# A change to a kernel

A Trainium2 kernel in raw Bass. Each change is traced through the code before it is run; then its result is given, and at the end why.

## The inputs

From the reference program:

~~~python
D_MODEL = 1024
BATCH = 1
SEQ = 1024
DEPTH = 1
MEM_LEN = 256
RW_HEADS = 8
RW_HEAD_DIM = 64
RW_WIDTH = RW_HEADS * RW_HEAD_DIM
DECAY_LORA = 64
AAA_LORA = 64
GATE_LORA = 128
RW_COLS = 3 * RW_WIDTH + DECAY_LORA + AAA_LORA + GATE_LORA
GN_EPS = 64e-5
ML_HEADS = 4
ML_HEAD_DIM = 128
ML_WIDTH = ML_HEADS * ML_HEAD_DIM
ML_CONV = 4
ML_CHUNK = 64
ML_COLS = 4 * ML_WIDTH + 2 * ML_HEADS
ML_NORM_EPS = 1e-6
IN_COLS = RW_COLS + ML_COLS + 2 * D_MODEL
D_FF = 2816
FFN_HALF = 0.5
XA_HEADS = 4
XA_HEAD_DIM = D_MODEL // XA_HEADS
NORM_EPS = 1e-5
kernel_name = "hybrid_rwkv7_mlstm_macaron_memxattn"
~~~

The reference program's inputs, by name, type and shape:

~~~text
x: float32 [1, 1024, 1024]
mem: float32 [1, 256, 1024]
ffn1_norm: float32 [1, 1024]
ffn1_w_gate: float32 [1, 1024, 2816]
ffn1_w_up: float32 [1, 1024, 2816]
ffn1_w_down: float32 [1, 2816, 1024]
mix_norm: float32 [1, 1024]
w_in: float32 [1, 1024, 5896]
rw_mu: float32 [1, 1792]
rw_w0: float32 [1, 512]
rw_w2: float32 [1, 64, 512]
rw_a0: float32 [1, 512]
rw_a2: float32 [1, 64, 512]
rw_g2: float32 [1, 128, 512]
rw_k_k: float32 [1, 512]
rw_k_a: float32 [1, 512]
rw_r_k: float32 [1, 8, 64]
rw_gn_w: float32 [1, 512]
rw_gn_b: float32 [1, 512]
ml_conv_w: float32 [1, 4, 1024]
ml_conv_b: float32 [1, 1024]
ml_i_b: float32 [1, 4]
ml_f_b: float32 [1, 4]
ml_norm: float32 [1, 512]
w_up_rw: float32 [1, 512, 1024]
w_up_ml: float32 [1, 512, 1024]
w_out: float32 [1, 1024, 1024]
xa_norm: float32 [1, 1024]
mem_norm: float32 [1, 1024]
xa_wq: float32 [1, 1024, 1024]
xa_wkv: float32 [1, 1024, 2048]
xa_wo: float32 [1, 1024, 1024]
ffn2_norm: float32 [1, 1024]
ffn2_w_gate: float32 [1, 1024, 2816]
ffn2_w_up: float32 [1, 1024, 2816]
ffn2_w_down: float32 [1, 2816, 1024]
final_norm: float32 [1024]
~~~

## The kernel

This version passes the check below. Parts that the changes do not touch are left out, as marked.

~~~python
from contextlib import ExitStack, nullcontext
import numpy as np
import concourse.bass as bass
from concourse import mybir
P = 128
D = 1024
T = 1024
KD = D // P
HALF = 512
NHALF = T // HALF
MEM = 256
FF = 2816
FFC = FF // P
FF_PARTS = (8, 8, 6)
SEG = 128
NSEG = T // SEG
NH = 8
HD = 64
# ... lines 19 to 59 left out
        self.sem, self.names, self.n = sem, names, len(names)
# ... lines 61 to 90 left out
def layer_kernel(nc, a, out):
    ctx = ExitStack()
    sems = {}
    def sem(name):
        if name not in sems:
            sems[name] = ctx.enter_context(nc.semaphore(name))
        return sems[name]
# ... lines 98 to 109 left out
    top = {}
    def place(group, after, name, shape, dt=F32):
        at = top.get(group, top[after] if after else base)
        size = int(np.prod(shape[1:])) * 4
        top[group] = at + (size + 63) // 64 * 64
        assert top[group] <= end, (group, name, top[group] - end)
        return nc.alloc_sbuf_tensor_at(name, shape, dt, offset=at)
# ... lines 117 to 122 left out
    raw = place("common", "small", "raw", [P, 2, KD * P])
    whi = place("common", "small", "whi", [P, 2, KD * P], F32R)
    wlo = place("common", "small", "wlo", [P, 2, KD * P], F32R)
# ... lines 126 to 137 left out
        at = top[first] + byte
        assert at + int(np.prod(shape[1:])) * 4 <= edge
        return nc.alloc_sbuf_tensor_at(name, shape, dt, offset=at)
    ROW = 4 * T
    nt_a, nms_a = inside("x", 6 * ROW, "nt_a", [P, T]), inside("x", 7 * ROW, "nms_a", [P, T])
    nrm = nc.alloc_sbuf_tensor_at("nrm", [P, T], F32, offset=top["x"] + 9 * ROW)
    dead = base + 4 * C_LOW
    nt_b = nc.alloc_sbuf_tensor_at("nt_b", [P, T], F32, offset=dead)
    nms_b = nc.alloc_sbuf_tensor_at("nms_b", [P, T], F32, offset=dead + ROW)
    assert dead + 2 * ROW <= base + 4 * NCONST
# ... lines 148 to 165 left out
    levels_at = top["mix"]
    Wr = mix("Wr", (P, NH, SEG), F32R)
    Qr = nc.alloc_sbuf_tensor_at("Qr", [P, NH, SEG], F32R, offset=levels_at)
    cum = nc.alloc_sbuf_tensor_at("cum", [P, RC, DEC], F32, offset=levels_at)
    masked_at = top["mix"]
    AL = mix("AL", (P, 2, NH, SEG), F32R)
    ksq, ssc, rinv, nw = (nc.alloc_sbuf_tensor_at(n, [P, RC, SEG], F32, offset=masked_at + k * 4 * RC * SEG)
# ... lines 173 to 180 left out
    gtoks = nc.alloc_sbuf_tensor_at("gtoks", [P, NSEG * MH], F32, offset=(base + 4 * C_SEL + 31) // 32 * 32)
# ... lines 182 to 184 left out
    CN = mix("CN", (P, 2, MH, SEG))
    ifr, brow, nrow, mrow, arow, erow, grow = (
        nc.alloc_sbuf_tensor_at(n, [MH, T], F32, offset=top["x"] + k * ROW)
        for k, n in enumerate(("ifr", "brow", "nrow", "mrow", "arow", "erow", "grow")))
    assert top["proj"] <= top["x"]
    top["fill"] = top["mix"]
    hq = place("fill", None, "hq", [P, HROWS, HALF], F32R)
    assert top["fill"] >= top["x"] + 10 * ROW
    gw = place("fill", None, "gw", [P, 2, 2, KD * P], F32R)
    ev = place("fill", None, "ev", [P, 2, HALF])
    graw = nc.alloc_sbuf_tensor_at("graw", [P, 2, KD * P], F32, offset=top["x"] + 7 * ROW)
    assert top["fill"] <= edge, top["fill"] - edge
# ... lines 197 to 201 left out
    h_at = top["common"] - 2 * KD * ROW
    def in_h(byte, name, shape, dt=F32):
        assert byte + int(np.prod(shape[1:])) * 4 <= 2 * KD * ROW
        return nc.alloc_sbuf_tensor_at(name, shape, dt, offset=h_at + byte)
    KB = 1024
    qT = in_h(0, "qT", [P, KD, T])
    kTx = in_h(32 * KB, "kTx", [P, KD, MEM])
    vx = in_h(40 * KB, "vx", [P, 2, D])
    memhi = in_h(48 * KB, "memhi", [P, KD, MEM], F32R)
    memlo = in_h(56 * KB, "memlo", [P, KD, MEM], F32R)
    qs = in_h(48 * KB, "qs", [P, KD, SEG])
# ... lines 213 to 218 stand in the diff
    memr = nc.alloc_sbuf_tensor_at("memr", [P, 3, MEM], F32, offset=dead + 4 * KB)
    G = [nc.alloc_psum_tensor(f"G{n}", [P, NHALF, HALF], F32) for n in range(4)]
    def flat(ap):
        return ap.rearrange("p a b -> p (a b)")
    def con(col, n=P, rows=P):
        return cst[0:rows, col:col + n]
# ... lines 225 to 229 left out
    credit = 64
    consts_in = sem("consts_in")
    x_in = sem("x_in")
    xc_in = [sem(f"xc_in{n}") for n in range(KD)]
    vec_in = sem("vec_in")
    nr_made = sem("nr_made")
    f_silu = sem("f_silu")
    f_scaled = sem("f_scaled")
    xr_in = sem("xr_in")
# ... lines 239 to 244 stand in the diff
    act_free = sem("act_free")
    dve_free = sem("dve_free")
    phase_end = sem("phase_end")
    dve_seq = sem("dve_seq")
    act_seq = sem("act_seq")
# ... lines 250 to 303 left out
    for f in (1, 2):
        if f == 2:
            stream += [(["rw_in"], PLAIN, 8, 0), (["rw_in"], RW_UNITS - PLAIN, 8, PLAIN), (["ml_in"], 2 * MH, 8, 0),
                       (["if_in"], 1, 8, 0), (["ml_in"], MH, 8, 2 * MH), (["ml_in"], MH, 8, 3 * MH), (["up"], KD, 8, 0), (["w_out"], KD, 8, 0), (["wq"], KD, 8, 0),
                       (["wkv"], 2 * KD, 8, 0), (["wo"], KD, 8, 0)]
        first = 0
        for part, c_ in enumerate(FF_PARTS):
            stream.append(([f"wg{f}", f"wu{f}"], c_, 8, first))
            stream.append(([f"wd{f}_{part}"], KD, c_, 0))
# ... lines 313 to 322 left out
    class Count:
# ... lines 324 to 326 left out
        def advance(self, unit=0, act=0, dve=0, a=0, z=0, norm=0, norms=0):
            self.unit += unit
            self.act += act
            self.dve += dve
            self.a += a
            self.z += z
            self.norm += norm
            self.norms += norms
# ... lines 335 to 340 left out
    def pipelined(eng, iteration, ahead=None):
# ... lines 342 to 347 left out
        else:
            iteration(0, True, False)
            with eng.Fori(1, NSEG) as i:
                iteration(i, True, True)
        iteration(NSEG, False, True)
    def bank_act(n):
        return G[n % 2]
# ... lines 355 to 357 left out
    def _(sp):
        def segment(ap, i):
            return ap.rearrange("u p t -> p u t")[:, :, bass.ds(i * SEG, SEG)]
        def decays(i):
            for n, dst in enumerate((argb, Eb, nmb)):
                src = rows_d[n][:, bass.ds(i * SEG, SEG)].partition_broadcast(P)
                sp.dma_start(dst[:], src).then_inc(bc_in, 16)
        def gate_weights(f):
            k = f % 2
            sp.dma_start(gw[:, k].rearrange("p s c -> p (s c)").bitcast(F32), gw_d[f % GATES]).then_inc(gw_in[k], 16)
        def tokens(h):
            sp.dma_start(hq[:].rearrange("p n t -> p (n t)").bitcast(F32), h_d[h]).then_inc(hq_in, 16)
        def segment_io(i):
            more = i < NSEG - 1
            for r in range(PER_SEG):
                f = i * PER_SEG + r
                sp.wait_ge(fill_made, f + 1)
                if f + 2 < GATES * NHALF:
                    gate_weights(f + 2)
                sp.wait_ge(ev_made, f + 2)
# ... lines 378 to 380 left out
                sp.dma_start(gates_u[f % GATES][:, h * HALF:(h + 1) * HALF], ev[:, r % 2]).then_inc(ev_out[r % 2], 16)
                if r == 0 and more:
                    sp.wait_ge(*f_dve.at("Mu", i))
                    sp.dma_start(zs[:], segment(zrw_d, i + 1)).then_inc(zs_in, 16)
                    sp.wait_ge(*m_dve.at("qe", i))
                    sp.dma_start(zm[:, 0:3 * MH], segment(zml_d[0:3 * MH], i + 1)).then_inc(zm_in, 16)
            sp.wait_ge(*m_pool.at("y3", i))
            sp.dma_start(segment(y_d[RC:KD], i), myo[:]).then_inc(ym_out, 16)
            if more:
                decays(i + 1)
                sp.dma_start(zm[:, 3 * MH:], segment(zml_d[3 * MH:], i + 1)).then_inc(zo_in, 16)
            if i * PER_SEG + PER_SEG == GATES:
                sp.wait_ge(hq_in, 2 * 16)
                sp.sem_inc(hq_ok, NSEG // 2)
        def mixers_io():
            sp.wait_ge(phase_end, 3 * MIX_FREE)
            sp.dma_start(zs[:], segment(zrw_d, 0)).then_inc(zs_in, 16)
            sp.wait_ge(rows_out, 3 * 16)
            decays(0)
            sp.dma_start(zm[:, 0:3 * MH], segment(zml_d[0:3 * MH], 0)).then_inc(zm_in, 16)
            sp.wait_ge(h_out, (2 * NHALF + 1) * 16)
            tokens(0)
            for k in range(2):
                sp.wait_ge(gw_out[k], (GATES // 2 + 1) * 16)
                gate_weights(k)
            sp.dma_start(zm[:, 3 * MH:], segment(zml_d[3 * MH:], 0)).then_inc(zo_in, 16)
            sp.wait_ge(hq_in, 16)
            sp.sem_inc(hq_ok, NSEG // 2)
            for i in range(NSEG):
                segment_io(i)
            sp.wait_ge(phase_end, 3 * MIX_DONE)
        for k in range(2):
            sp.sem_inc(gw_out[k], 16)
            sp.sem_inc(ev_out[k], 16)
        for names, n, tiles, first, u0 in runs():
            w, m = tiles * P, len(names)
            def load(k, name, idx, u):
                sp.wait_ge(split_made, u + (credit - 1))
                sp.dma_start(raw[:, k, 0:w], a[name][idx]).then_inc(raw_in[k], 16)
            def store_split(k, g):
                sp.wait_ge(gate_split, g * 2 + 6)
# ... lines 422 to 427 stand in the diff
                for r in range(rounds):
                    for j, name in enumerate(names):
                        o = r * m + j
                        load((u0 + o) % 2, name, i * rounds + (r + first), i * (rounds * m) + (u0 + o))
                    if stage is not None:
                        g = i * rounds + (r + stage)
                        if peeled and r == 0:
                            sp.wait_ge(nrm_made, 1)
                        sp.wait_ge(gate_split, g * 2 + 2)
                        sp.dma_start(graw[:, r], a["gates_in"][g]).then_inc(graw_in[r], 16)
                        if not (peeled and r == 0):
                            store_split(1 - r, g - 1)
            if stage == 0:
                body(0, True)
                with sp.Fori(1, n // rounds) as i:
                    body(i, False)
            else:
                with loop(sp, n // rounds) as i:
# ... lines 446 to 449 left out
    def _(pool):
        pool.sem_inc(split_made, credit)
        pool.sem_inc(hi_made, credit)
# ... lines 453 to 455 left out
        tt = nc.gpsimd.tensor_tensor
        def copies(col):
            return con(col).unsqueeze(1).to_broadcast([P, NH, P])
        def ahead(i):
# ... lines 460 to 462 left out
            tt(ksq[:], kk[:], kk[:], ALU.mult).then_inc(*l_pool.sig("sq"))
        def iteration(i, front, back, more=True):
# ... lines 465 to 491 left out
            pool.wait_ge(*m_act.at("D", i))
# ... lines 493 to 495 left out
            tt(Tr[:], copies(C_ID), AL[:, 0].bitcast(F32), ALU.subtract).then_inc(*F.sig("T0"))
# ... lines 497 to 511 left out
            tt(Uf[:], copies(C_ID), Ur[:].bitcast(F32), ALU.subtract).then_inc(*F.sig("IU"))
            if more:
                ahead(i + 1)
            pool.wait_ge(*m_dve.at("y1", i))
            tt(hm[:], hm[:], vbc("ml_norm", SEG), ALU.mult).then_inc(*M.sig("y2"))
            pool.wait_ge(*M.at("y2", i))
            pool.wait_ge(ym_out, i * 16 + 16)
            pool.wait_ge(zo_in, i * 16 + 16)
# ... lines 520 to 527 stand in the diff
                nc.gpsimd.tensor_tensor(whi[:, k, 0:w], raw[:, k, 0:w], zero[:].to_broadcast([P, w]),
                                        ALU.add).then_inc(hi_made, 1)
                pool.wait_ge(hi_made, u + (credit + 1))
                nc.gpsimd.tensor_tensor(wlo[:, k, 0:w], raw[:, k, 0:w], whi[:, k, 0:w].bitcast(F32),
                                        ALU.subtract).then_inc(split_made, 1)
            def gate_split_unit(k, g, turn):
# ... lines 534 to 537 left out
                tt(gw[:, k, 1], graw[:, k], gw[:, k, 0].bitcast(F32), ALU.subtract).then_inc(gate_split, 1)
            if names == ["up"]:
                pool.wait_ge(phase_end, 3 * MIX_READY)
                pipelined(pool, iteration, ahead)
            stage = staged.get((names[0], first))
            rounds = 2 if total > 1 else 1
# ... lines 544 to 550 stand in the diff
    def _(pe):
        c = Count()
        pe.sem_inc(unit_used, credit)
        for s in PE_STEPS:
            pe.sem_inc(s.sem, s.n)
        def tile3(dst, k, t, hi, lo, start, stop):
            wh, wl = whi[:, k, t * P:(t + 1) * P], wlo[:, k, t * P:(t + 1) * P]
            nc.tensor.matmul(dst, wh, hi, start=start, stop=False)
            nc.tensor.matmul(dst, wh, lo, start=False, stop=False)
            return nc.tensor.matmul(dst, wl, hi, start=False, stop=stop)
        def product(bank, k, tiles, hi, lo, chunk_ready=None):
            if chunk_ready:
                for n, t in enumerate(tiles):
                    chunk_ready(t)
                    for h in range(NHALF):
                        cols = slice(h * HALF, (h + 1) * HALF)
                        last = tile3(bank[:, h, :], k, t, hi[:, n, cols], lo[:, n, cols], n == 0, n == len(tiles) - 1)
                return last
            for h in range(NHALF):
                cols = slice(h * HALF, (h + 1) * HALF)
                for n, t in enumerate(tiles):
                    last = tile3(bank[:, h, :], k, t, hi[:, n, cols], lo[:, n, cols], n == 0, n == len(tiles) - 1)
            return last
        def unit_ready(u):
            pe.wait_ge(split_made, u + (credit + 1))
        def act_bank(n):
            pe.wait_ge(act_free, n + (credit - 1))
        def dve_bank(n):
            pe.wait_ge(dve_free, n + (credit - 1))
        def pairs(n, first, body):
            if first:
                body(0, True)
                with pe.Fori(1, n // 2) as i:
# ... lines 584 to 587 left out
        def gemm(n, by, tiles=8, hi=hhi, lo=hlo, chunk_ready=None, after_first=None):
            count = c.act if by == "act" else c.dve
            def body(i, first):
                for r in range(min(n, 2)):
                    (act_bank if by == "act" else dve_bank)(i * 2 + (count + r))
                    unit_ready(i * 2 + (c.unit + r))
                    bank = (bank_act if by == "act" else bank_dve)(count + r)
                    product(bank, (c.unit + r) % 2, range(tiles), hi, lo,
                            chunk_ready if first and r == 0 else None).then_inc(unit_used, 1)
# ... lines 597 to 599 left out
            c.advance(unit=n, act=n if by == "act" else 0, dve=n if by == "dve" else 0)
        def norm(acc, width):
            c.sq += 4
            c.norms += 1
            pe.wait_ge(*nsq_dve.at("add1", c.sq - 1))
            pe.wait_ge(consts_in, CONSTS * 16)
            dve_bank(c.dve)
            cols = min(width, HALF)
            for h in range(width // cols):
                last = nc.tensor.matmul(bank_dve(c.dve)[:, h, 0:cols], con(C_ONES), acc[:, h * cols:(h + 1) * cols],
# ... lines 610 to 614 left out
        def ffn(nt):
            for part, n in enumerate(FF_PARTS):
                def body(i, first):
                    for r in range(2):
                        act_bank(i * 2 + (c.act + r))
                        unit_ready(i * 4 + (c.unit + 2 * r))
                        product(bank_act(c.act + r), (c.unit + 2 * r) % 2, range(KD), hhi, hlo,
                                norm_chunk if first and r == 0 else None).then_inc(unit_used, 1)
# ... lines 623 to 627 left out
                        product(bank_dve(c.dve + r), (c.unit + 2 * r + 1) % 2, range(KD), hhi,
                                hlo).then_inc(unit_used, 1)
# ... lines 630 to 643 left out
        def iteration(i, front, back, more=True):
# ... lines 645 to 680 left out
            if front:
                gates(3)
                pe.wait_ge(*f_act.at("Zc", i - 1))
                pe.wait_ge(*l_pool.at("sq", i))
# ... lines 685 to 765 left out
            for n in range(1, LEVELS):
# ... lines 767 to 786 left out
                if n == 3:
                    pe.wait_ge(*m_act.at("aden", i))
                    for h in range(MH):
                        dst = m0[:, h * SEG:(h + 1) * SEG]
                        nc.tensor.matmul(dst, mvtok[:, h, :], Pb[:, h, :], start=True, stop=False)
                        last = nc.tensor.matmul(dst, CN[:, 0, h, :], qe[:, h, :], start=False, stop=True)
# ... lines 793 to 820 left out
            for n, e, r, rows in heads:
                last = nc.tensor.matmul(g2[rows, 1, r * P:(r + 1) * P], atok[:, r, rows], Uf[:, n, :],
                                        start=True, stop=True)
            last.then_inc(*F.sig("Wst"))
            for n, e, r, rows in heads:
                last = nc.tensor.matmul(g0[:, 0, n * HD:(n + 1) * HD], Bm[:, n, :], vtok[:, r, rows],
# ... lines 827 to 839 left out
        def merge():
            def output_chunk(t):
                pe.wait_ge(*sp_dve.at(f"l{t % 2}", t // 2))
            def body(i, first):
                for r in range(2):
                    for n in range(2):
                        if r == 0:
                            dve_bank(i * 2 + (c.dve + n))
                        else:
                            act_bank(i * 2 + (c.act + n))
                        if n == 0:
                            unit_ready(i * 2 + (c.unit + r))
                        bank = bank_dve(c.dve + n) if r == 0 else bank_act(c.act + n)
                        last = product(bank, (c.unit + r) % 2, range(n * RC, (n + 1) * RC),
                                       yhi[:, n * RC:(n + 1) * RC, :], ylo[:, n * RC:(n + 1) * RC, :],
                                       output_chunk if first and r == 0 else None)
                    last.then_inc(unit_used, 1)
# ... lines 857 to 882 stand in the diff
            if back:
                pe.wait_ge(*xp_dve.at("p", j))
                for h in range(XH):
                    for m in range(2):
                        last = nc.tensor.transpose(flat(g1[:])[:, (2 * h + m) * P:(2 * h + m + 1) * P],
                                                   px[:, h, m * P:(m + 1) * P], con(C_ID))
                last.then_inc(*xo_pe.sig("T"))
            if front:
                pe.wait_ge(*xp_act.at("e", i - 1))
                pe.wait_ge(*xp_act.at("q", i))
                for h in range(XH):
                    for n in range(2):
                        last = nc.tensor.matmul(flat(g0[:])[:, h * MEM:(h + 1) * MEM], qs[:, 2 * h + n, :],
                                                kTx[:, 2 * h + n, :], start=n == 0, stop=n == 1)
                last.then_inc(*xp_pe.sig("S"))
            if back:
                pe.wait_ge(*xo_act.at("pt", j))
                pe.wait_ge(*xo_dve.at("lo", j - 1))
                for n in range(KD):
                    for m in range(2):
                        last = nc.tensor.matmul(flat(g2[:])[:, n * P:(n + 1) * P], vx[:, m, n * P:(n + 1) * P],
                                                pxt[:, n // 2, m, :], start=m == 0, stop=m == 1)
                last.then_inc(*xo_pe.sig("O"))
        ffn(nt_a[:])
# ... lines 907 to 911 left out
        act_bank(c.act)
        pe.wait_ge(rows_made, 1)
        for n in range(NSEG):
            last = nc.tensor.matmul(bank_act(c.act)[:, 0, n * MH:(n + 1) * MH], grow[:, n * SEG:(n + 1) * SEG],
# ... lines 916 to 928 left out
        norm(memr[:, 2, :], MEM)
# ... lines 930 to 936 left out
        ffn(nt_b[:])
        norm(nt_b[:], T)
    @block.scalar
    def _(act):
        c = Count()
        act.sem_inc(act_free, credit)
# ... lines 943 to 947 left out
        def park_tokens():
            act.wait_ge(*nh_dve.at("l1", c.norm - 1))
            for q in range(NHALF):
                for n, src in enumerate((hhi, hlo)):
                    dst = h_d[q][:, n * KD * HALF:(n + 1) * KD * HALF].rearrange("p (k t) -> p k t", k=KD)
                    act.dma_start(dst, src[:, :, q * HALF:(q + 1) * HALF].bitcast(F32)).then_inc(h_out, 16)
# ... lines 954 to 958 left out
        def output_ready(u):
            act.wait_ge(unit_used, u + (credit + 1))
        def split_chunks(gain, hi, ready, park=False):
            for k in range(KD):
# ... lines 963 to 966 left out
                if gain:
                    activation(hi[:, k, :], x_, ACT.Copy, scale=v1(gain, k)).then_inc(*nh_act.sig(f"c{k % 2}"))
                act.wait_ge(*nsq_dve.at(f"add{k % 2}", c.sq + k // 2 - 1))
                activation(nsq[:, k % 2, :], x_, ACT.Square).then_inc(*nsq_act.sig(f"sq{k % 2}"))
            c.sq += 4
            c.norm += 4 if gain else 0
        def residual(gain, hi, park=False):
            def ready(k):
                act.wait_ge(dve_free, c.dve + k + 1 + credit)
# ... lines 976 to 985 left out
        def mem_norm():
            for k in range(KD):
                act.wait_ge(*nsq_dve.at(f"add{k % 2}", c.sq + k // 2 - 1))
                activation(memq[:, k % 2, :], memx[:, k, :], ACT.Square).then_inc(*nsq_act.sig(f"sq{k % 2}"))
            c.sq += 4
            norm_root(memr[:, 0, :], memr[:, 1, :])
            for k in range(KD):
                act.wait_ge(*mh_dve.at(f"h{k % 2}", k // 2))
                activation(memhi[:, k, :], memh[:, k % 2, :], ACT.Copy).then_inc(*mh_act.sig(f"c{k % 2}"))
        def ffn(gain, hi, nms, park=False):
            norm_root(nms, nrx[:])
            for n in FF_PARTS:
                with loop(act, n // 2) as i:
                    for r in range(2):
                        act.wait_ge(act_free, i * 2 + (c.act + r + 1 + credit))
                        activation(s0[:], s0[:], ACT.Silu).then_inc(f_silu, 1)
                        act.wait_ge(dve_free, i * 2 + (c.dve + r + 1 + credit))
                        activation(ahi[:, i * 2 + r, :], s1[:], ACT.Copy).then_inc(a_hi, 1)
# ... lines 1004 to 1007 left out
        def store_z(dst, r, turn):
            act.dma_start(dst, po[:, r, :]).then_inc(z_out[r], 16)
# ... lines 1010 to 1017 left out
        def project_ml():
# ... lines 1019 to 1027 left out
            act.wait_ge(act_free, c.act + credit)
            act.dma_start(ifr[:], ifs[0:MH, :]).then_inc(x_in, 16)
            act.dma_start(grow[:], ifs[MH:2 * MH, :]).then_inc(x_in, 16)
            for i in range(MH // 2):
                for r in range(2):
                    act.wait_ge(act_free, i * 2 + (c.act + r + 1 + credit))
# ... lines 1034 to 1037 left out
            with act.Fori(0, MH // 2) as i:
                for r in range(2):
                    act.wait_ge(act_free, i * 2 + (c.act + r + 1 + credit))
# ... lines 1041 to 1048 left out
            activation(gtoks[:], bank_act(c.act)[:, 0, 0:NSEG * MH], ACT.Copy).then_inc(gtoks_made, 1)
            act.sem_inc(act_free, 1)
# ... lines 1051 to 1056 left out
        def store_output(j):
            act.wait_ge(*b_pool.at("y4", j))
            act.dma_start(y_d[0:RC].rearrange("r p t -> p r t")[:, :, bass.ds(j * SEG, SEG)], yo[:]).then_inc(yr_out, 16)
        def ahead_gate(i):
            activation(gsig[:], zs[:, 13, :], ACT.Tanh, scale=0.5).then_inc(*l_act.sig("gt"))
        def ahead(i, gate=True):
            act.wait_ge(zs_in, i * 16 + 16)
            activation(lora[0:HD, :], zs[0:HD, 12, :], ACT.Tanh).then_inc(*l_act.sig("th"))
            activation(lora[HD:P, :], zs[HD:P, 12, :], ACT.Copy).then_inc(*l_act.sig("ad"))
# ... lines 1066 to 1076 left out
        def iteration(i, front, back, more=True):
# ... lines 1078 to 1080 left out
            if front:
                log_exp_tables()
                activation(gtok[:], gtoks[:, bass.ds(i * MH, MH)], ACT.Copy).then_inc(*M.sig("gtok"))
# ... lines 1084 to 1091 left out
            if back:
# ... lines 1093 to 1097 left out
                for e in range(2):
                    rows = slice(e * HD, (e + 1) * HD)
                    activation(flat(Ys[rows]), g2[rows, e, :], ACT.Copy).then_inc(*B.sig(f"Y{e}"))
            if front:
                act.wait_ge(*m_pe.at("kT", i))
                activation(flat(mktok[:]), m0, ACT.Copy).then_inc(*M.sig("ktok"))
# ... lines 1104 to 1106 left out
                for name, dst, src in (("a", atok, g0[:, 0, :]), ("v", vtok, g1[:, 1, :]), ("b", btok, g0[:, 1, :]),
# ... lines 1108 to 1111 left out
                    activation(flat(dst[:]), src, ACT.Copy).then_inc(*F.sig(f"{name}tok"))
                act.wait_ge(*m_pe.at("vT", i))
                activation(flat(mvtok[:]), m0, ACT.Copy).then_inc(*M.sig("vtok"))
# ... lines 1115 to 1118 left out
                last.then_inc(*M.sig("D"))
# ... lines 1120 to 1127 left out
            for n in range(1, LEVELS):
                act.wait_ge(*f_pe.at(f"W{n}", i))
                activation(flat(Wr[:]), flat(g1[:]), ACT.Copy).then_inc(*F.sig(f"Wc{n}"))
                if n > 1:
                    act.wait_ge(*f_pe.at(f"V{n - 1}", i))
                    activation(flat(Tr[:]), flat(g2[:]), ACT.Copy).then_inc(*F.sig(f"Tc{n - 1}"))
# ... lines 1134 to 1143 left out
            activation(flat(Tr[:]), flat(g2[:]), ACT.Copy).then_inc(*F.sig(f"Tc{LEVELS - 1}"))
# ... lines 1145 to 1147 left out
            activation(flat(W1m[:]), g2[:, 1, :], ACT.Copy).then_inc(*F.sig("W1c"))
            act.wait_ge(*f_pe.at("Z", i))
            activation(flat(Zm[:]), g0[:, 0, :], ACT.Copy).then_inc(*F.sig("Zc"))
# ... lines 1151 to 1153 left out
            activation(flat(gout[:]), g2[:, 0, :], ACT.Copy).then_inc(*F.sig("gev"))
# ... lines 1155 to 1164 left out
        def split_load(src, hi):
            with act.Fori(0, KD // 2) as i:
                for r in range(2):
                    act.wait_ge(*sp_dve.at(f"l{r}", i + (c.split - 1)))
                    act.dma_start(ysg[:, r, :], src[i * 2 + r]).then_inc(sp_in[r], 16)
                for r in range(2):
                    act.wait_ge(sp_in[r], (i + (c.split + 1)) * 16)
                    activation(hi[:, i * 2 + r, :], ysg[:, r, :], ACT.Copy).then_inc(*sp_act.sig(f"c{r}"))
            c.split += 4
        def merge():
# ... lines 1175 to 1181 left out
            def chunks(i, more):
                for r in range(2):
                    act.wait_ge(sg_in[r], i * 32 + 32)
                    activation(sg[:, r], sg[:, r], ACT.Sigmoid).then_inc(*mg_act.sig(f"s{r}"))
                    act.wait_ge(*mg_dve.at(f"mo{r}", i))
                    activation(hhi[:, i * 2 + r, :], mo[:, r, :], ACT.Copy).then_inc(*mg_act.sig(f"h{r}"))
                    if more:
                        load_gates(i + 1, r)
            with act.Fori(0, KD // 2 - 1) as i:
# ... lines 1191 to 1208 stand in the diff
            if front:
                act.wait_ge(*xp_pe.at("S", i - 1))
                activation(qs[:], qT[:, :, bass.ds(i * SEG, SEG)], ACT.Copy).then_inc(*xp_act.sig("q"))
            if back:
                act.wait_ge(*xo_pe.at("T", j))
                activation(pxt[:].rearrange("p h m t -> p (h m t)"), flat(g1[:]), ACT.Copy).then_inc(*xo_act.sig("pt"))
            if front:
                act.wait_ge(*xp_dve.at("nmx", i))
                for h in range(XH):
                    last = activation(sx[:, h, :], flat(g0[:])[:, h * MEM:(h + 1) * MEM], ACT.Exp, scale=XA_SCALE,
                                      bias=mx[:, XH + h:XH + h + 1], accum_out=mx[:, 2 * XH + h:2 * XH + h + 1])
                last.then_inc(*xp_act.sig("e"))
            if back:
                act.wait_ge(*xo_pe.at("O", j))
                activation(ahi[:, :, bass.ds(j * SEG, SEG)], flat(g2[:]).rearrange("p (k t) -> p k t", k=KD),
                           ACT.Copy).then_inc(*xo_act.sig("hi"))
# ... lines 1225 to 1227 left out
        for dst, src in const_loads:
            act.dma_start(dst, src).then_inc(consts_in, 16)
# ... lines 1230 to 1233 left out
        ffn("mix_norm", hhi, nms_a[:], park=True)
# ... lines 1235 to 1249 left out
        act.wait_ge(unit_used, c.unit + credit)
        for k in range(KD):
            act.dma_start(xT[:, k, :], x_park[:, k, :]).then_inc(xc_in[k], 16)
        residual("xa_norm", ahi)
        norm_root(nms_b[:], nrx[:])
        act.wait_ge(nr_made, 1)
        act.dma_start(memx[:], a["mem"]).then_inc(x_in, 16)
# ... lines 1257 to 1262 stand in the diff
        pipelined(act, attend)
        barrier(act, c)
        residual("ffn2_norm", hhi)
        ffn(None, None, nms_b[:])
        norm_root(nms_b[:], nrx[:])
        for k in range(KD):
# ... lines 1269 to 1272 left out
    def _(dve):
        c = Count()
        dve.sem_inc(dve_free, credit)
# ... lines 1276 to 1279 left out
        tt, ts, stt = nc.vector.tensor_tensor, nc.vector.tensor_scalar, nc.vector.scalar_tensor_tensor
# ... lines 1281 to 1284 left out
        def output_ready(u):
            dve.wait_ge(unit_used, u + (credit + 1))
        def add_squares(k, sq, t):
            n, it = k % 2, c.sq + k // 2
            dve.wait_ge(*nsq_act.at(f"sq{n}", it))
            dve.wait_ge(*(nsq_dve.at("add0", it) if n else nsq_dve.at("add1", it - 1)))
            tt(t, t, sq[:, n, :], ALU.add).then_inc(*nsq_dve.sig(f"add{n}"))
        def split_chunk(k, gain, hi, lo, t):
            if gain:
                dve.wait_ge(*nh_act.at(f"c{k % 2}", c.norm + k // 2))
                stt(lo[:, k, :], xT[:, k, :], v1(gain, k), hi[:, k, :].bitcast(F32), ALU.mult,
                    ALU.subtract).then_inc(*nh_dve.sig(f"l{k % 2}"))
            add_squares(k, nsq, t)
        def split_chunks(gain, hi, lo, t, ready):
# ... lines 1299 to 1302 left out
            c.sq += 4
            c.norm += 4 if gain else 0
        def residual(scale, gain, hi, lo, t, loaded=None):
            def ready(k):
                output_ready(c.unit + k)
# ... lines 1308 to 1311 left out
                dve.wait_ge(dve_free, c.dve + k + 1 + credit)
            split_chunks(gain, hi, lo, t, ready)
            c.advance(unit=KD, dve=KD)
        def partial(scale):
            with loop(dve, KD // 2) as i:
                for r in range(2):
                    output_ready(i * 2 + (c.unit + r))
                    x_ = xT[:, i * 2 + r, :]
                    stt(x_, flat(bank_dve(c.dve + r)[:]), scale, x_, ALU.mult, ALU.add).then_inc(dve_free, 1)
            c.advance(unit=KD, dve=KD)
        def norm_root(width, ms, r, t):
            dve.wait_ge(norm_sum, c.norms + 1)
            src_ps = bank_dve(c.dve)
            src_ps = flat(src_ps[:]) if width == T else src_ps[:, 0, 0:width]
            ts(ms, src_ps, 1.0 / D, EPS, ALU.mult, ALU.add).then_inc(norm_ms, 1)
            dve.wait_ge(norm_r, c.norms + 1)
            step(stt(t, r, -0.5, r, ALU.mult, ALU.mult))
            step(tt(t, t, ms, ALU.mult))
# ... lines 1330 to 1340 stand in the diff
                dve.wait_ge(*mh_dve.at(f"l{n}", k // 2 - 1))
                stt(memh[:, n, :], memx[:, k, :], v1("mem_norm", k), r, ALU.mult, ALU.mult).then_inc(*mh_dve.sig(f"h{n}"))
                if n:
                    for m in range(2):
                        dve.wait_ge(*mh_act.at(f"c{m}", k // 2))
                        tt(memlo[:, k - 1 + m, :], memh[:, m, :], memhi[:, k - 1 + m, :].bitcast(F32),
                           ALU.subtract).then_inc(*mh_dve.sig(f"l{m}"))
        def ffn(gain, hi, lo, nt, nms):
            norm_root(T, nms, nrx[:], nt)
            for n in FF_PARTS:
                with loop(dve, n // 2) as i:
                    for r in range(2):
                        output_ready(i * 4 + (c.unit + 2 * r))
                        dve.wait_ge(dve_free, i * 2 + (c.dve + r + credit))
                        tt(s0[:], flat(bank_act(c.act + r)[:]), nrx[:], ALU.mult).then_inc(act_free, 1)
                        dve.wait_ge(f_silu, i * 2 + (c.a + r + 1))
                        tt(s0[:], s0[:], nrx[:], ALU.mult).then_inc(f_scaled, 1)
                        output_ready(i * 4 + (c.unit + 2 * r + 1))
# ... lines 1359 to 1362 left out
                        tt(alo[:, i * 2 + r, :], s1[:], ahi[:, i * 2 + r, :].bitcast(F32),
                           ALU.subtract).then_inc(a_lo, 1)
                c.advance(unit=2 * n, act=n, dve=n, a=n)
# ... lines 1366 to 1368 left out
        def evacuate(dst, n):
            return tt(dst, flat(bank_act(n)[:]), nrm[:], ALU.mult)
        def project_rw():
            with dve.Fori(0, RW_UNITS // 2) as i:
                for r in range(2):
                    output_ready(i * 2 + (c.unit + r))
# ... lines 1375 to 1377 left out
                    dve.sem_inc(act_free, 1)
                    tt(pd[:, r, :], stg[:, r, 2:2 + T], stg[:, r, 3:3 + T], ALU.subtract).then_inc(*rp_dve.sig(f"d{r}"))
                    dve.wait_ge(*rp_dve.at(f"d{r}", i))
                    dve.wait_ge(z_out[r], (i + 1) * 16)
                    stt(po[:, r, :], pd[:, r, :], vec[:, bass.ds(i * 2 + (VCOL["rw_mu"] + r), 1)], stg[:, r, 3:3 + T],
                        ALU.mult, ALU.add).then_inc(*rp_dve.sig(f"m{r}"))
            c.advance(unit=RW_UNITS, act=RW_UNITS, z=RW_UNITS // 2)
        def project_ml():
            with dve.Fori(0, MH) as i:
                for r in range(2):
                    output_ready(i * 2 + (c.unit + r))
                    def w(name):
                        return vec[:, bass.ds(i * 2 + (VCOL[name] + r), 1)]
# ... lines 1391 to 1393 left out
                    dve.sem_inc(act_free, 1)
# ... lines 1395 to 1401 left out
            c.advance(unit=2 * MH, act=2 * MH, z=MH)
            output_ready(c.unit)
            evacuate(ifs[:], c.act).then_inc(act_free, 1)
            c.advance(unit=1, act=1)
        def project_values(n):
            with loop(dve, n) as i:
                for r in range(2):
                    output_ready(i * 2 + (c.unit + r))
                    dve.wait_ge(z_out[r], (i + (c.z + 1)) * 16)
                    evacuate(po[:, r, :], c.act + r).then_inc(act_free, 1)
# ... lines 1412 to 1419 left out
        def iteration(i, front, back):
# ... lines 1421 to 1427 left out
            def gram(name, dst, src, mask):
                nc.vector.copy_predicated(dst[:], copies(mask).bitcast(U32), three(flat(src[:]))).then_inc(*F.sig(name))
# ... lines 1430 to 1440 left out
            if front:
# ... lines 1442 to 1449 left out
                tt(dec[:], cum[:], hend[:].to_broadcast([P, RC, DEC]), ALU.subtract).then_inc(*F.sig("cc"))
# ... lines 1451 to 1497 left out
            dve.wait_ge(*m_act.at("D", i))
# ... lines 1499 to 1503 left out
            tt(Ur[:], copies(C_ID), three(flat(g1[:])), ALU.subtract).then_inc(*F.sig("U0"))
# ... lines 1505 to 1508 left out
            for n in range(1, LEVELS):
# ... lines 1510 to 1521 left out
                tt(flat(Ur[:]), flat(Ur[:]).bitcast(F32), flat(g0[:]), ALU.subtract).then_inc(*F.sig(f"U{n}"))
# ... lines 1523 to 1538 left out
            tt(flat(Qr[:]), flat(Uf[:]), flat(g1[:]), ALU.subtract).then_inc(*F.sig("Q"))
# ... lines 1540 to 1546 left out
            for n, (name, src) in enumerate((("C", g0[:, 1, :]), ("N", m0))):
                dve.wait_ge(*m_pe.at(f"d{name}", i))
                part = CN[:, n].rearrange("p h t -> p (h t)")
                tt(part, part, src, ALU.add).then_inc(*M.sig(name))
        def mlstm_rows():
# ... lines 1552 to 1559 left out
            for n in range(NSEG):
                cols = slice(n * SEG, (n + 1) * SEG)
# ... lines 1562 to 1570 left out
        def split_load(hi, lo):
            with dve.Fori(0, KD // 2) as i:
                for r in range(2):
                    dve.wait_ge(*sp_act.at(f"c{r}", i + c.split))
                    tt(lo[:, i * 2 + r, :], ysg[:, r, :], hi[:, i * 2 + r, :].bitcast(F32),
                       ALU.subtract).then_inc(*sp_dve.sig(f"l{r}"))
            c.split += 4
        def merge():
            S = mg_dve
            with dve.Fori(0, KD // 2) as i:
                for r in range(2):
                    output_ready(i * 2 + (c.unit + r))
                    dve.wait_ge(*mg_act.at(f"s{r}", i))
                    dve.wait_ge(*S.at(f"l{r}", i - 1))
                    banks = [bank_act(c.act + n) if r else bank_dve(c.dve + n) for n in range(2)]
# ... lines 1586 to 1588 left out
                    dve.sem_inc(act_free if r else dve_free, 2)
                    tt(mo[:, r, :], mo[:, r, :], sg[:, r, 1, :], ALU.add).then_inc(*S.sig(f"mo{r}"))
                    dve.wait_ge(*mg_act.at(f"h{r}", i))
                    tt(hlo[:, i * 2 + r, :], mo[:, r, :], hhi[:, i * 2 + r, :].bitcast(F32),
                       ALU.subtract).then_inc(*S.sig(f"l{r}"))
            c.advance(unit=KD, act=KD, dve=KD)
        def attend(i, front, back):
            S, (g0, g1, g2, g3) = xp_dve, G
            j = i - 1
            if front:
# ... lines 1599 to 1607 left out
                tt(px[:], sx[:], mx[:, 3 * XH:4 * XH].unsqueeze(2).to_broadcast([P, XH, MEM]),
                   ALU.mult).then_inc(*S.sig("p"))
            if back:
                dve.wait_ge(*xo_act.at("hi", j))
                cols = bass.ds(j * SEG, SEG)
                tt(alo[:, :, cols], flat(g2[:]).rearrange("p (k t) -> p k t", k=KD), ahi[:, :, cols].bitcast(F32),
                   ALU.subtract).then_inc(*xo_dve.sig("lo"))
# ... lines 1615 to 1621 left out
        ffn("mix_norm", hhi, hlo, nt_a[:], nms_a[:])
# ... lines 1623 to 1645 left out
        step(nc.vector.memset(memr[:, 2, :], 0.0))
        dve.sem_inc(nr_made, 1)
        def queries(first, n):
            for k in range(first, first + n):
                output_ready(c.unit)
                tt(qT[:, k, :], flat(bank_act(c.act)[:]), nrx[:], ALU.mult).then_inc(act_free, 1)
# ... lines 1652 to 1660 stand in the diff
        residual(1.0, "ffn2_norm", hhi, hlo, nt_b[:])
        ffn(None, None, None, nt_b[:], nms_b[:])
        norm_root(T, nms_b[:], nrx[:], nt_b[:])
        assert c.seq == FINAL_SEQ, c.seq
        for k in range(KD):
            x_ = xT[:, k, :]
            stt(x_, x_, v1("final_norm", k), nrx[:], ALU.mult, ALU.mult).then_inc(dve_seq, 1)
    ctx.close()
def constants():
    c = np.zeros((P, NCONST), np.float32)
    p, f = np.arange(P)[:, None], np.arange(P)[None, :]
# ... lines 1672 to 1680 left out
    c[:, C_ADD:C_ADD + P] = np.where(p <= f, 0.0, -1e30)
    c[:, C_RST:C_RST + RC * DEC] = np.arange(RC * DEC) % DEC != 0
    for h in range(MH):
        c[h, C_SEL + h * P:C_SEL + (h + 1) * P] = 1
    c[:, C_RSC] = 10 * np.log(2.0)
    return c
def kernel(**inputs):
    import concourse.bacc as bacc
    from concourse.bass_utils import run_bass_kernel_spmd
    g = {k: np.asarray(v) for k, v in inputs.items()}
    def units(w):
        k, n = w.shape[0] // P, w.shape[1] // P
        return np.ascontiguousarray(w.reshape(k, P, n, P).transpose(2, 1, 0, 3).reshape(n, P, k * P))
    def cols(v):
        return v.reshape(-1, P).T
    arrays = {}
    for f in ("ffn1", "ffn2"):
        n = f[-1]
        arrays[f"wg{n}"] = units(g[f"{f}_w_gate"][0])
        arrays[f"wu{n}"] = units(g[f"{f}_w_up"][0])
        at = 0
        for part, c in enumerate(FF_PARTS):
            arrays[f"wd{n}_{part}"] = units(g[f"{f}_w_down"][0][at * P:(at + c) * P])
# ... lines 1704 to 1706 left out
    arrays["rw_in"] = units(w_in[:, :rw])
    arrays["ml_in"] = units(w_in[:, rw:rw + mlc])
    wif = np.zeros((D, P), np.float32)
    wif[:, :2 * MH] = w_in[:, rw + mlc:rw + mlc + 2 * MH]
    arrays["if_in"] = units(wif)
    gates = rw + mlc + 2 * MH
    arrays["gates_in"] = units(w_in[:, gates:])
# ... lines 1714 to 1720 stand in the diff
    arrays["x"] = np.ascontiguousarray(g["x"][0].T.reshape(KD, P, T).transpose(1, 0, 2))
    arrays["mem"] = np.ascontiguousarray(g["mem"][0].T.reshape(KD, P, MEM).transpose(1, 0, 2))
    vecs = {n: g[n] if n == "final_norm" else g[n][0] for n, _ in VECS if n in g}
    for j in range(4):
        vecs[f"conv_w{j}"] = g["ml_conv_w"][0, j]
    vecs["conv_b"] = g["ml_conv_b"][0]
    arrays["vecs"] = np.ascontiguousarray(np.concatenate([cols(vecs[n].reshape(-1)) for n, _ in VECS], axis=1))
    arrays["gate_b"] = np.ascontiguousarray(np.stack([g["ml_i_b"][0], g["ml_f_b"][0]], axis=1))
    arrays["consts"] = constants()
    nc = bacc.Bacc("TRN2", target_bir_lowering=False, num_devices=1)
    aps = {n: nc.dram_tensor(f"in_{n}", v.shape, F32, kind="ExternalInput").ap() for n, v in arrays.items()}
    out = nc.dram_tensor("out", [KD, P, T], F32, kind="ExternalOutput").ap()
    layer_kernel(nc, aps, out)
    res = run_bass_kernel_spmd(nc, [{f"in_{n}": v for n, v in arrays.items()}], core_ids=[0])
    return res.results[0]["out"].reshape(D, T).T.reshape(1, T, D)
~~~

## The check

Each version is built for the chip and then run in the instruction-level simulator with its race detector on. The run must end, and the outputs must be finite and agree with the reference within bounds. A version can fail by a data race, a semaphore race, a deadlock, NaN or inf, wrong values, a read of memory that it has not written, or a refusal by the build. The simulator fills memory that was never written with NaN and refuses most reads of bytes that still belong to an earlier tile. The race detector takes semaphore waits and drains, with what follows from them, as order. Queue order serves between TensorE's matmuls and transposes, except in the row-tile case below; on another engine it does not order a compute instruction's write after an earlier compute instruction's read, whatever the distance. It also counts as data races, when nothing orders them, two engines on one PSUM bank and 32-partition quadrant, reads included; two matmuls from different row tiles of one tiling mode into one bank and quadrant; and two Pool instructions in which different Q7 cores both read or both write the same 16 partitions, the cores being counted from each operand's start partition. A wait on an engine's compute instruction covers its earlier compute instructions. Most reads of SBUF or PSUM bytes last written under another tensor's name are refused, padding included.

## Change 1, to the kernel above

~~~diff
--- before.py
+++ after.py
@@ -213,6 +213,8 @@
     sx = in_h(52 * KB, "sx", [P, XH, MEM])
     px = in_h(56 * KB, "px", [P, XH, MEM])
     pxt = in_h(60 * KB, "pxt", [P, XH, 2, SEG])
+    rawkv = nc.alloc_sbuf_tensor_at("rawkv", [P, 2 * KD - 2, KD * P], F32, offset=top["x"])
+    assert top["x"] + (2 * KD - 2) * KD * P * 4 <= top["ffn"]
     memx = nc.alloc_sbuf_tensor_at("memx", [P, KD, MEM], F32, offset=edge - 8192)
     memq = nc.alloc_sbuf_tensor_at("memq", [P, 2, MEM], F32, offset=dead)
     memh = nc.alloc_sbuf_tensor_at("memh", [P, 2, MEM], F32, offset=dead + 2 * KB)
@@ -239,6 +241,7 @@
     zero_made = sem("zero_made")
     pool_ready = sem("pool_ready")
     raw_in = [sem("raw_in0"), sem("raw_in1")]
+    kv_in = [sem(f"kv_in{n}") for n in range(2 * KD - 2)]
     hi_made = sem("hi_made")
     split_made = sem("split_made")
     unit_used = sem("unit_used")
@@ -422,6 +425,13 @@
                 sp.dma_start(gw_d[g], gw[:, k].rearrange("p s c -> p (s c)").bitcast(F32)).then_inc(gw_out[k], 16)
             if names == ["up"]:
                 mixers_io()
+            if names == ["wkv"]:
+                for u in range(2):
+                    load((u0 + u) % 2, "wkv", u, u0 + u)
+                sp.wait_ge(unit_used, u0 + credit)
+                for u in range(2, n):
+                    sp.dma_start(rawkv[:, u - 2, :], a["wkv"][u]).then_inc(kv_in[u - 2], 16)
+                continue
             stage = staged.get((names[0], first))
             rounds = 1 if m % 2 == 0 or n == 1 else 2
             def body(i, peeled):
@@ -520,8 +530,13 @@
             tt(myo[:], hm[:], zm[:, 12:16, :], ALU.mult).then_inc(*M.sig("y3"))
         nc.gpsimd.memset(zero[:], 0.0).then_inc(zero_made, 1)
         pool.wait_ge(zero_made, 1)
+        aside = 0
         for names, n, tiles, first, u0 in runs():
             w, total = tiles * P, n * len(names)
+            if names == ["wkv"]:
+                aside = len(kv_in) // 2
+                pool.wait_ge(split_made, u0 + n + credit)
+                continue
             def split(k, u, turn):
                 pool.wait_ge(unit_used, u + (credit - 1))
                 pool.wait_ge(raw_in[k], turn * 16)
@@ -544,7 +559,7 @@
             with loop(pool, total // rounds) as i:
                 for r in range(rounds):
                     u = u0 + r
-                    split(u % 2, i * rounds + u, i + (u // 2 + 1))
+                    split(u % 2, i * rounds + u, i + (u // 2 + 1 - aside))
                     if stage is not None:
                         gate_split_unit(r, i * rounds + (r + stage), i + (stage // 2 + 1))
     @block.tensor
@@ -857,26 +872,31 @@
             pairs(KD, True, body)
             c.advance(unit=KD, act=KD, dve=KD)
         def keys_values():
-            for part in range(2):
-                with pe.Fori(0, KD // 2) as i:
-                    for r in range(2):
-                        act_bank(i * 2 + (c.act + r))
-                        unit_ready(i * 2 + (c.unit + r))
-                        k = (c.unit + r) % 2
-                        bank = bank_act(c.act + r)
-                        if part == 0:
-                            for t in range(KD):
-                                last = tile3(bank[:, 0, 0:MEM], k, t, memhi[:, t, :], memlo[:, t, :], t == 0, t == KD - 1)
-                        else:
-                            for m in range(2):
-                                rows, dst = slice(m * P, (m + 1) * P), bank[:, m, 0:P]
-                                for t in range(KD):
-                                    wh, wl = whi[:, k, t * P:(t + 1) * P], wlo[:, k, t * P:(t + 1) * P]
-                                    nc.tensor.matmul(dst, memhi[:, t, rows], wh, start=t == 0, stop=False)
-                                    nc.tensor.matmul(dst, memhi[:, t, rows], wl, start=False, stop=False)
-                                    last = nc.tensor.matmul(dst, memlo[:, t, rows], wh, start=False, stop=t == KD - 1)
+            with pe.Fori(0, KD // 2) as i:
+                for r in range(2):
+                    act_bank(i * 2 + (c.act + r))
+                    unit_ready(i * 2 + (c.unit + r))
+                    for t in range(KD):
+                        last = tile3(bank_act(c.act + r)[:, 0, 0:MEM], (c.unit + r) % 2, t, memhi[:, t, :],
+                                     memlo[:, t, :], t == 0, t == KD - 1)
+                    last.then_inc(unit_used, 1)
+            c.advance(unit=KD, act=KD)
+            with pe.Fori(0, KD // 4) as i:
+                for r in range(2):
+                    act_bank(i * 2 + (c.act + r))
+                    for h in range(2):
+                        unit_ready(i * 4 + (c.unit + 2 * r + h))
+                        k = (c.unit + h) % 2
+                        for m in range(2):
+                            rows, dst = slice(m * P, (m + 1) * P), bank_act(c.act + r)[:, m, 0:2 * P]
+                            for n in range(KD // 2):
+                                t, cols = h * (KD // 2) + n, slice(n * 2 * P, (n + 1) * 2 * P)
+                                nc.tensor.matmul(dst, memhi[:, t, rows], whi[:, k, cols], start=t == 0, stop=False)
+                                nc.tensor.matmul(dst, memhi[:, t, rows], wlo[:, k, cols], start=False, stop=False)
+                                last = nc.tensor.matmul(dst, memlo[:, t, rows], whi[:, k, cols], start=False,
+                                                        stop=t == KD - 1)
                         last.then_inc(unit_used, 1)
-                c.advance(unit=KD, act=KD)
+            c.advance(unit=KD, act=KD // 2)
         def attend(i, front, back):
             g0, g1, g2, g3 = G
             j = i - 1
@@ -1191,18 +1211,30 @@
                 chunks(i, True)
             chunks(KD // 2 - 1, False)
             c.advance(unit=KD, act=KD, dve=KD)
+        def key_weights(u):
+            k, at = (c.unit + u) % 2, c.unit + u
+            if u < 2:
+                act.wait_ge(raw_in[k], (at // 2 + 1) * 16)
+                src = raw[:, k, :]
+            else:
+                act.wait_ge(kv_in[u - 2], 16)
+                src = rawkv[:, u - 2, :]
+            if u == 0:
+                act.wait_ge(split_made, at + credit)
+            act.wait_ge(unit_used, at + (credit - 1))
+            activation(whi[:, k, :], src, ACT.Copy).then_inc(hi_made, 1)
         def keys_values():
-            with act.Fori(0, KD // 2) as i:
-                for r in range(2):
-                    output_ready(i * 2 + (c.unit + r))
-                    activation(kTx[:, i * 2 + r, :], bank_act(c.act + r)[:, 0, 0:MEM], ACT.Copy).then_inc(act_free, 1)
-            c.advance(unit=KD, act=KD)
-            with act.Fori(0, KD // 2) as i:
-                for r in range(2):
-                    output_ready(i * 2 + (c.unit + r))
-                    activation(vx[:, :, bass.ds((i * 2 + r) * P, P)], bank_act(c.act + r)[:, :, 0:P],
+            for u in range(2 * KD):
+                output_ready(c.unit + u)
+                if u + 2 < 2 * KD:
+                    key_weights(u + 2)
+                if u < KD:
+                    activation(kTx[:, u, :], bank_act(c.act + u)[:, 0, 0:MEM], ACT.Copy).then_inc(act_free, 1)
+                elif u % 2:
+                    n = (u - KD) // 2
+                    activation(vx[:, :, n * 2 * P:(n + 1) * 2 * P], bank_act(c.act + KD + n)[:, :, 0:2 * P],
                                ACT.Copy).then_inc(act_free, 1)
-            c.advance(unit=KD, act=KD)
+            c.advance(unit=2 * KD, act=KD + KD // 2)
         def attend(i, front, back):
             g0, g1, g2, g3 = G
             j = i - 1
@@ -1257,6 +1289,8 @@
         act.wait_ge(x_in, 5 * 16)
         mem_norm()
         c.advance(unit=KD, act=KD)
+        for u in range(2):
+            key_weights(u)
         act.wait_ge(act_free, c.act + credit)
         keys_values()
         barrier(act, c)
@@ -1330,11 +1364,12 @@
             step(stt(r, t, 1.5, r, ALU.add, ALU.mult))
             dve.sem_inc(dve_free, 1)
             c.advance(norms=1, dve=1)
+        def mem_squares():
+            for k in range(KD):
+                add_squares(k, memq, memr[:, 2, :])
+            c.sq += 4
         def mem_norm():
             ms, r, t = (memr[:, n, :] for n in range(3))
-            for k in range(KD):
-                add_squares(k, memq, t)
-            c.sq += 4
             norm_root(MEM, ms, r, t)
             for k in range(KD):
                 n = k % 2
@@ -1652,9 +1687,21 @@
                 c.advance(unit=1, act=1)
         queries(0, 2)
         dve.wait_ge(x_in, 5 * 16)
+        mem_squares()
+        queries(2, 2)
         mem_norm()
-        queries(2, KD - 2)
-        c.advance(unit=2 * KD, act=2 * KD)
+        queries(4, 3)
+        def key_weights(u):
+            k, at = (first_kv + u) % 2, first_kv + u
+            dve.wait_ge(hi_made, at + (credit + 1))
+            src = raw[:, k, :] if u < 2 else rawkv[:, u - 2, :]
+            tt(wlo[:, k, :], src, whi[:, k, :].bitcast(F32), ALU.subtract).then_inc(split_made, 1)
+        first_kv = c.unit + 1
+        key_weights(0)
+        queries(7, 1)
+        for u in range(1, 2 * KD):
+            key_weights(u)
+        c.advance(unit=2 * KD, act=KD + KD // 2)
         barrier(dve, c)
         pipelined(dve, attend)
         barrier(dve, c)
@@ -1714,7 +1761,9 @@
     arrays["up"] = units(np.concatenate([g["w_up_rw"][0], g["w_up_ml"][0]], axis=0))
     arrays["w_out"] = units(g["w_out"][0])
     arrays["wq"] = units(g["xa_wq"][0])
-    arrays["wkv"] = units(g["xa_wkv"][0])
+    wkv = g["xa_wkv"][0]
+    values = wkv[:, D:].reshape(2, KD // 2, P, KD // 2, 2 * P).transpose(3, 0, 2, 1, 4).reshape(KD, P, KD * P)
+    arrays["wkv"] = np.ascontiguousarray(np.concatenate([units(wkv[:, :D]), values], axis=0))
     arrays["wo"] = units(g["xa_wo"][0])
     arrays["lora_wa"] = np.concatenate([g["rw_w2"][0], g["rw_a2"][0]], axis=0)
     arrays["lora_g"] = np.ascontiguousarray(g["rw_g2"][0])
~~~

### Trace

1. Hunks in order:
- `rawkv` [P,14,1024] F32 at `top["x"]`, 57344 bytes.
- Fourteen semaphores `kv_in`.
- SP: `wkv` branch, two loads into `raw`, fourteen into `rawkv`.
- Pool: skips `wkv`, waits on `split_made`, sets `aside`; `raw_in` turn becomes `u // 2 + 1 - aside`.
- PE: keys as before; values in 256-column products, four act banks, two units each.
- ACT: `key_weights` writes `whi`; `keys_values` unrolled; two weights made before the `act_free` wait.
- DVE: `mem_squares` split from `mem_norm`, queries regrouped 2,2,3,1, `wlo` made on DVE.
- Host: value half of `wkv` rearranged.

2. Unit counts. Let U be the first wkv unit. PE and ACT reach it with `c.unit` = U. DVE has run queries 2+2+3 = 7, so `c.unit` = U-1 and `first_kv = c.unit + 1` = U. After `queries(7, 1)` it is U. All three advance unit by 16. Act counts: PE 8 + 4, ACT `KD + KD // 2` = 12, DVE 12. They agree.

3. raw slots. SP loads U and U+1 with `wait_ge(split_made, u + (credit - 1))`, so units U-2 and U-1 are split. Each slot gets one load where eight units were counted, so seven turns are missing. `aside = 14 // 2 = 7` matches, for wo and all of ffn2. SP needs no turn. ACT's `(at // 2 + 1) * 16` precedes the skip, so it is exact.

4. Does `rawkv` overwrite live bytes? SP waits `unit_used >= U + credit`, so all eight wq products are complete. `residual("xa_norm", ahi)` indicates that wq reads `ahi` and its low part; those PE reads are done, and PE had waited for their writers. The region ends at 57344, asserted within `top["ffn"]`. For `memx`: `hq` must end at or above `top["x"]` + 40960; `gw` (16384) and `ev` (4096) follow. Since the assert names `top["fill"] >= top["x"] + 10 * ROW` after hq, the guaranteed floor of `edge` is 40960 + 20480 = 61440, hence a `memx` start of at least 53248. That alone does not clear 57344.

5. Correction of that bound by liveness. ACT loads `memx` before wq ends, while wq still reads 65536 bytes of high and low operands, [P,8,1024] each. `memx` therefore lies outside those operands. If they start at `top["x"]`, 57344 bytes fit inside them. The placement lines of `ahi`, `alo`, `s0`, `s1` and `nrx` are left out. Moreover `memx` has its last read in DVE `mem_norm`, while DVE's query 4 follows it, and PE's query 6 needs query 4 freed. `unit_used = U + credit` therefore comes after every `memx` read on DVE; ACT's squares precede those. Even an overlap would be ordered. `nrx` is read by query 7 after the SP wait; its address is not printed.

6. Hi and lo pipeline. ACT u=0 waits `raw_in`, `split_made >= U + credit` and `unit_used >= U + credit - 1`. Pool has finished all its work, so Pool's waits on `hi_made`, at most U+credit, cannot be met by ACT's increments. DVE waits `hi_made >= U + credit + 1` and increments `split_made`; SP's last wait there, for load U+1, needs U+credit, which Pool alone supplies. Can DVE overwrite a `wlo` slot in use? ACT waited for unit u-2's products before raising `hi_made`, which carries the order over. `whi` of u-2 was also read by DVE; PE waits `split_made` for that unit before using it, so `unit_used` covers that read.

7. Loop by hand. ACT trip 0: unit U done, then weights U+2 from `rawkv[:,0]` after `kv_in[0]`, then `kTx[:,0]` and `act_free`. Trip 7: weights U+9 from `rawkv[:,7]`. Trip 13: weights U+15 from `rawkv[:,13]`. Trips 14 and 15 make none. PE unit u+1 needs only the bank freed in trip u-1. DVE reads under the same tensor name, ordered behind the DMA by ACT's wait and `hi_made`.

8. Circular wait at the handover? ACT's hi(U) needs query 6 on PE, which needs query 4 freed; DVE has run `queries(4, 3)`. DVE's lo(U) then waits for it and runs query 7. ACT's hi(U+1) needs query 7 on PE, which needs query 5 freed. ACT's `wait_ge(act_free, c.act + credit)` needs DVE query 7, which needs only hi(U) beforehand. No cycle. This wait also separates DVE's increments of `act_free` from ACT's.

9. Memory norm order. PE's position of `norm(memr[:, 2, :], MEM)` within wq is left out. The old DVE order consumed two queries before it, so PE could place it after at most four; the new order puts squares after query 1 and the root after query 3. With PE at two, `norm` finds its squares ready; with PE at four, queries 2 and 3 are already issued. Both run. The steps and `c.sq`, `c.norms` stay equal, so `FINAL_SEQ` holds.

10. Value layout. Reshape (2,4,128,4,256) is h,n,p,g,c; the transpose gives g,h,p,n,c, so column n*256+c of unit 2g+h holds column g*256+c of row (4h+n)*128+p. PE uses `t = h*4+n` and the same columns. Start falls at t=0, stop at t=7. The two open groups m=0 and m=1 lie in separate 2 KiB banks, and the Trainium skill's PSUM page confines the first-matmul clear to its bank, so neither clears the other. 256 fp32 fit in one bank.

11. Value evacuation. `last.then_inc(unit_used, 1)` sits inside the h loop: 16 increments in total. ACT u=9 reads bank act+8, u=15 bank act+11; PE writes act+8..11. PE's next bank is the other G, and `act_bank` waits for reuse. On even u no bank is freed. `vx` receives 4 × 256 = 1024 columns for both m.

12. Handback. Pool waits `split_made >= U + 16 + credit` before wo, so its `hi_made` increments follow all of ACT's. SP's wo load waits for U+14's split, long after `raw` was read for U and U+1. Attend's writes to `ahi` over `rawkv` follow the barrier and PE's use of unit U+15, which required DVE's last read.

13. Operands: ACT Copy F32 to F32R and DVE subtract into F32R match existing uses; no Pool or DMA touches PSUM. Fourteen more semaphores against the 256 on the core, of which some are reserved; the existing total is not printed.

14. Weighing: no fault follows from the printed lines. The riskiest access is the DMA into `rawkv` over the wq operands, closed by `sp.wait_ge(unit_used, u0 + credit)`; the unseen address of `nrx` and the semaphore total remain. The forecast is that it passes.

Verdict before the run: it passes the check (chance of passing: 85 in 100).

### Result

The version passed the check. It also gave the right result on a Trainium2 chip.

## Why change 1 passed

A near version failed with a semaphore race:

~~~text
SemaphoreRace: Pool (I-1793) increments semaphore 133:hi_made from 203 to 204 and is not ordered after DVE (I-11250)'s wait for it >= 203, which can be met by Activation (I-9567) (incremented it to 203) and also by this update: on hardware the wait may pass after either.
~~~

From that version to this one:

~~~diff
--- before.py
+++ after.py
@@ -536,4 +536,5 @@
             if names == ["wkv"]:
                 aside = len(kv_in) // 2
+                pool.wait_ge(split_made, u0 + n + credit)
                 continue
             def split(k, u, turn):
~~~

The weakest point is the handover of `hi_made`. For the `wkv` units ACT increments it and DVE waits on it; from the first `wo` unit Pool increments it again. `pool.wait_ge(split_made, u0 + n + credit)` keeps this right. DVE raises `split_made` to that value with its last `wlo`, issued after its last wait on `hi_made`, so no Pool increment can meet a DVE wait.

The near version lacks only that line. The printed stream puts 123 units before `wkv`, so the last of its units is 138, and DVE waits for 138 + 65 = 203, the number in the message. Pool's update from 203 to 204 is its first for `wo`, unit 139. Its remaining guards are `pool.wait_ge(unit_used, u + (credit - 1))`, which asks for 202 and is met by unit 137, and the wait on `raw_in[k]`, whose load SP issues once `split_made` is 202, with unit 137's split. Nothing there waits for unit 138's `whi` or DVE's wait on it. DVE could pass on Pool's increment and subtract a `whi` that ACT had not finished (not run on a chip).

The rule, that a wait which one engine's increment can meet must not also be open to being met by a second engine's unordered increment instead, comes from the message.

The trace in hindsight. The forecast was right. Step 12 decided it: it cites the `split_made` wait and the order of Pool's increments after ACT's, which is enough even without DVE's wait for 203, but step 14 ranks another access as riskiest.

Step 7, "needs only the bank freed in trip u-1", is false: PE also calls `unit_ready`, which waits for DVE's split. Step 8, "which needs only hi(U) beforehand", is false: `queries` also calls `output_ready`, so query 7's product is needed.

Steps 4 and 5 rested on left-out placements, step 9 on the left-out place of PE's memory norm, step 13 on an unprinted semaphore total. The pass settles that the build has enough semaphores and that the checker found no fault at `nrx` or in the norm order.

To carry over. When some units' increments of a shared semaphore move to another engine, check that the old engine's first later increment is ordered after the last wait on the moved ones, or after the increments that this wait counts, not merely after an older unit's use.
